# A change to a kernel

A Trainium2 kernel in raw Bass. Each change is traced through the code before it is run; then its result is given, and at the end why.

## The inputs

From the reference program:

~~~python
D_MODEL = 1024
BATCH = 1
SEQ = 256
DEPTH = 2
N_A_LAYERS = DEPTH // 2
N_B_LAYERS = DEPTH - N_A_LAYERS
A_CHUNK = 128
A_GROUPS = 8
A_WIDTH = 2 * D_MODEL
A_GROUP_DIM = A_WIDTH // A_GROUPS
B_HEADS = 16
B_HEAD_DIM = D_MODEL // B_HEADS
B_BLOCK = 256
B_TOPK = 3
B_QCHUNK = 32
N_EXPERTS = 64
TOP_K = 8
N_GROUPS = 8
TOPK_GROUPS = 4
EXPERT_DIM = 256
SHARED_DIM = 256
ROUTED_SCALE = 2.5
MOE_ROW_BLOCK = 128
RMS_EPS = 1e-6
LN_EPS = 1e-5
NEG_INF = -1e30
POOL_GROUPS = 4
POOL_GROUP_DIM = 128
POOL_WIDTH = POOL_GROUPS * POOL_GROUP_DIM
POOL_WINDOWS = (2, 4, 8, 16)
LRU_HEADS = 10
LRU_HEAD_DIM = 128
LRU_WIDTH = LRU_HEADS * LRU_HEAD_DIM
CONV_WIDTH = 4
LRU_C = 8.0
D_FF = 2816
EPS = 1e-6
IN_WIDTH = POOL_WIDTH + 2 * LRU_WIDTH + 2 * D_MODEL
_drawn_inputs = setup_inputs
def setup_inputs(seed=0):
    out = dict(first_inputs(seed))
    for name, value in second_inputs(seed + 1).items():
        if name != "x":
            out[name + "_2"] = value
    return out
def setup_inputs(seed=0):
    import zlib
    import numpy as np
    out = dict(_drawn_inputs(seed))
    spreads = {}
    factors = {'norm_mix': 8.0,
     'norm_ffn': 2.809,
     'a_b_in': 8.0,
     'a_ln_g': 8.0,
     'a_ln_b': 8.0,
     'a_b_s': 8.0,
     'kv_norm': 8.0,
     'kv_ada_b': 8.0,
     'norm_ffn1_2': 4.689,
     'norm_mix_2': 3.841,
     'pool_b_2': 54.765,
     'conv_b_2': 3.251,
     'lru_b_a_2': 48.228,
     'lru_b_x_2': 24.067,
     'norm_ffn2_2': 5.632,
     'final_norm_2': 8.777}
    for name, (base, spread) in spreads.items():
        noise = np.random.default_rng([zlib.crc32(name.encode()), seed]).standard_normal(out[name].shape)
        drawn = base * np.exp(spread * noise) if base else spread * noise
        out[name] = __import__('jax').numpy.asarray(drawn.astype(out[name].dtype))
    for name, factor in factors.items():
        out[name] = (out[name] * factor).astype(out[name].dtype)
    return out
~~~

## The kernel

This version passes the check below. Parts that the changes do not touch are left out, as marked.

~~~python
from contextlib import ExitStack
import concourse.bass as bass
from concourse import mybir
from concourse.alu_op_type import AluOpType as ALU
ACT = mybir.ActivationFunctionType
AX = mybir.AxisListType
F32 = mybir.dt.float32
F32R = mybir.dt.float32r
BF16 = mybir.dt.bfloat16
I32 = mybir.dt.int32
D = 1024
S = 256
NE = 64
RMS_EPS = 1e-6
LN_EPS = 1e-5
NR = 10
NLOW = 7
NX = 9
NH = 5
NA = 3
LOOK = 2
SCR = 12800
MS = 7680
BUF = 28672
class Mark:
    def __init__(self, sem, value):
        self.sem = sem
        self.value = value
def flat(marks):
    out = []
    for m in marks:
        if isinstance(m, Mark):
            out.append(m)
        elif m is not None:
            out += flat(m)
    return out
class Queue:
    def __init__(self, sem):
        self.sem = sem
        self.ops = []
        self.told = 0
        self.seen = {}
    def do(self, build, *after, tell=True):
        top = {}
        for m in flat(after):
            if self.seen.get(m.sem.name, 0) < m.value:
                self.seen[m.sem.name] = m.value
                top[m.sem.name] = m
        self.ops.append(("op", list(top.values()), build, self.sem if tell else None))
        if tell:
            self.told += 1
            return Mark(self.sem, self.told)
        return None
    def dma(self, sem, count, out, in_, *after):
        self.do(lambda e: e.dma_start(out, in_).then_inc(sem, 16), *after, tell=False)
        return Mark(sem, 16 * count)
    def blk(self, build, *waits, tell=None, note=False):
        self.ops.append(("op", list(waits), build, self.sem if note else tell))
        if note:
            self.told += 1
            return Mark(self.sem, self.told)
        return None
    def loop(self, count, body):
        self.ops, keep = [], self.ops
        body()
        self.ops, inner = keep, self.ops
        self.ops.append(("loop", count, inner))
    def when(self, reg, value, body):
        self.ops, keep = [], self.ops
        body()
        self.ops, inner = keep, self.ops
        self.ops.append(("when", reg, value, inner))
    def step(self):
        self.ops.append(("step",))
    def restart(self):
        self.ops.append(("restart",))
    def replay(self, e):
        self.r = None
        self._replay(e, self.ops)
    def _replay(self, e, ops):
        for op in ops:
            if op[0] == "op":
                for w in op[1]:
                    if isinstance(w, Mark):
                        e.wait_ge(w.sem, w.value)
                    else:
                        e.wait_ge(w[0], self.r[w[1]])
                ins = op[2](e)
                if op[3] is not None:
                    ins.then_inc(op[3], 1)
            elif op[0] == "restart":
                if self.r is None:
                    self.r = {k: e.alloc_register(f"{self.sem.name}_{k}") for k in ("n1", "n2", "q", "g", "k")}
                e.reg_mov(self.r["n1"], 1)
                e.reg_mov(self.r["n2"], 2)
                e.reg_mov(self.r["q"], 0)
                e.reg_mov(self.r["g"], 1)
            elif op[0] == "step":
                r = self.r
                e.reg_alu(r["q"], r["n1"], 3, ALU.bitwise_and)
                e.reg_add(r["n1"], r["n1"], 1)
                e.reg_add(r["n2"], r["n2"], 1)
                e.reg_add(r["g"], r["n1"], 3)
                e.reg_alu(r["g"], r["g"], 2, ALU.logical_shift_right)
            elif op[0] == "loop":
                e.load(self.r["k"], op[1])
                with e.Fori(0, self.r["k"]):
                    self._replay(e, op[2])
            else:
                with e.If_eq(self.r[op[1]], op[2]):
                    self._replay(e, op[3])
def program(nc, I, out, upto=None, start=None):
    ctx = ExitStack()
    with ctx:
        _program(nc, ctx, I, out, upto, start)
def _program(nc, ctx, I, out, upto, start):
    def sb(name, shape, dt=F32):
        return ctx.enter_context(nc.sbuf_tensor("b_" + name, shape, dt))
    def sem(name):
        return ctx.enter_context(nc.semaphore("m_" + name))
    pe = Queue(sem("pe"))
    act = Queue(sem("act"))
    dve = Queue(sem("dve"))
    pool = Queue(sem("pool"))
    sp = Queue(sem("sp"))
    X = sb("x", [128, 2, D])
    MEM = sb("mem", [128, BUF])
    WH = sb("wh", [128, NH, 1024], F32R)
    WL = sb("wl", [128, NH, 1024], F32R)
    HH = sb("hh", [128, 8, S], F32R)
    HL = sb("hl", [128, 8, S], F32R)
    UH = sb("uh", [128, NA, 512], F32R)
    UL = sb("ul", [128, NA, 512], F32R)
    SA = sb("sa", [128, 2, 512])
    G1 = sb("g1", [128, D])
    G2 = sb("g2", [128, D])
    SC = MEM[:, BUF - SCR:BUF]
    MC = MEM[:, BUF - MS:BUF]
    IDN = sb("idn", [128, 128])
    ONE = sb("one", [128, 128])
    MB = sb("mb", [128, 128])
    LTR = sb("ltr", [128, 128])
    SL = sb("sl", [128, 128])
    SLI = sb("sli", [128, 128], I32)
    IDB = sb("idb", [128, 128], BF16)
    M0 = sb("m0", [128, 1])
    ZR = sb("zr", [128, 1])
    TH = sb("th", [128, 8])
    STK = sb("stk", [128, 3, 128])
    COL = sb("col", [128, 3, 128])
    AC = sb("ac", [128, 6, 8])
    SM = sb("sm", [128, 64])
    KC = sb("kc", [128, 160])
    PS = ctx.enter_context(nc.psum_tensor("psum", [128, 8, 512], F32))
    def bank(b):
        return PS[:, b, :]
    def f32(ap):
        return ap.bitcast(F32)
    def mm(o, l, r, start, stop, *after, tell=False):
        return pe.do(lambda e: e.matmul(o, l, r, start=start, stop=stop, skip_group_check=True),
                     *after, tell=tell)
    def transpose(o, i, *after, tell=False, start=True):
        k = i.shape[0]
        return pe.do(lambda e: e.matmul(o, i, IDN[0:k, 0:k], start=start, stop=True, is_transpose=True,
                                        skip_group_check=True), *after, tell=tell)
    def a_fn(o, i, fn, *after, bias=0.0, scale=1.0, accum=None):
        return act.do(lambda e: e.activation(o, i, fn, bias=bias, scale=scale, accum_out=accum)
                      if accum is not None else e.activation(o, i, fn, bias=bias, scale=scale), *after)
    def v_tt(o, a, b, op, *after):
        return dve.do(lambda e: e.tensor_tensor(o, a, b, op), *after)
    def v_ts(o, a, s1, s2, op0, op1, *after):
        return dve.do(lambda e: e.tensor_scalar(o, a, s1, s2, op0, op1), *after)
    def v_t1(o, a, s1, op0, *after):
        return dve.do(lambda e: e.tensor_scalar(o, a, s1, None, op0), *after)
    def v_stt(o, a, s, b, op0, op1, *after):
        return dve.do(lambda e: e.scalar_tensor_tensor(o, a, s, b, op0, op1), *after)
    def v_cs(o, a, b, init, *after):
        return dve.do(lambda e: e.tensor_tensor_scan(o, a, b, init, ALU.mult, ALU.add), *after)
    def v_cp(o, a, *after):
        return dve.do(lambda e: e.tensor_copy(o, a), *after)
    bank_free = [[] for _ in range(8)]
    sm_in = {}
    def load_small(q, name, o, i, *after):
        if name not in sm_in:
            sm_in[name] = [sem("in_" + name), 0]
        s = sm_in[name]
        s[1] += 1
        return q.dma(s[0], s[1], o, i, *after)
    def rows(ap):
        n = len(ap.shape)
        names = " ".join("abcd"[:n])
        return ap.rearrange(f"{names} -> ({names})").rearrange("(r p) -> r p", p=128)
# ... lines 193 to 203 left out
    for s, names in enumerate(stacks):
        r = 0
        for name, ap in names:
            v = rows(ap)
            n = v.shape[0]
            where[name] = (s, r)
            m = load_small(act, f"stk{s}", STK[r:r + n, s, :], v)
            r += n
        stk_in.append((m, r))
    def col(name, i):
        s, r = where[name]
        return COL[:, s, r + i:r + i + 1]
    def cols(name, i, n):
        s, r = where[name]
        return COL[:, s, r + i:r + i + n]
    k_one = dve.do(lambda e: e.memset(ONE[:], 1.0))
    k_idn = pool.do(lambda e: e.affine_select(IDN[:], ONE[:], pattern=[[-1, 128]], compare_op=ALU.is_equal,
                                              fill=0.0, base=0, channel_multiplier=1), k_one)
    k_z = dve.do(lambda e: e.memset(SA[:, 0, 0:128], 0.0))
    k_mb = pool.do(lambda e: e.affine_select(MB[:], SA[:, 0, 0:128], pattern=[[-1, 128]], compare_op=ALU.is_ge,
                                             fill=-8e30, base=0, channel_multiplier=1), k_z)
    k_ltr = pool.do(lambda e: e.affine_select(LTR[:], ONE[:], pattern=[[1, 128]], compare_op=ALU.is_gt,
                                              fill=0.0, base=0, channel_multiplier=-1), k_one)
    k_m0 = pool.do(lambda e: e.affine_select(M0[:], ONE[:, 0:1], pattern=[[0, 1]], compare_op=ALU.is_ge,
                                             fill=0.0, base=31, channel_multiplier=-1), k_one)
    k_sli = pool.do(lambda e: e.iota(SLI[:], [[0, 4], [1, 32]], base=0, channel_multiplier=0))
    k_sl = v_cp(SL[:], SLI[:], k_sli)
    k_idb = v_cp(IDB[:], IDN[:], k_idn)
    k_zr = dve.do(lambda e: e.memset(ZR[:], 0.0))
    a = v_cs(TH[:], ONE[:, 0:8], ONE[:, 0:8], 0.0, k_one)
    k_th = v_t1(TH[:], TH[:], 32.0, ALU.mult, a)
    col_m = []
    for s in range(3):
        m, r = stk_in[s]
        t = transpose(bank(s)[:, 0:r], STK[0:r, s, :], m, k_idn, tell=True)
# ... lines 239 to 241 left out
    SCOL = SM[:, 0:8]
    k_sc = a_fn(SCOL, cols("c", 0, 8), ACT.Silu, col_m[0])
    plan = []
    def up_src(w, c):
        return ("split", w.rearrange("(j p) f -> p j f", p=128)[:, :, 256 * c:256 * (c + 1)], 8)
    def down_src(w, c):
        return ("split", w[256 * c:256 * (c + 1), :].rearrange("(j p) f -> p j f", p=128), 2)
    def ada_src(w, c, j):
        return ("raw", w[128 * j:128 * (j + 1), 2048 * c:2048 * (c + 1)].unsqueeze(1), 1)
    class Tile:
        pass
    class Stream:
        def __init__(self):
            self.tiles = []
            self.freed = {}
            self.taken = 0
            self.halves = 0
            self.at = 0
            self.hfree = [[] for _ in range(NH)]
            self.pos = 0
            self.last = {}
            self.count = [0] * NR
            self.high = None
            self.sems = [sem(f"ring{i}") for i in range(NR)]
        def load(self):
            while len(self.tiles) < len(plan):
# ... lines 268 to 271 left out
                if pos >= top:
                    pos = 0
                old = self.last.get(pos)
                if old is not None and old not in self.freed:
                    return
# ... lines 277 to 310 left out
        def take(self, kind):
            self.load()
            self.split()
            t = self.tiles[self.taken]
            assert t.kind == kind, (t.kind, kind)
            self.taken += 1
            return t
        def done_half(self, t, k, mark):
            self.hfree[t.h[k][4]] = [mark]
        def done_raw(self, t, mark):
            self.freed[t.n] = [mark]
            self.load()
    W = Stream()
# ... lines 324 to 342 left out
    def up_tokens(t, b, ready, fresh=True):
# ... lines 344 to 359 left out
        return m
    def down(t, banks, uh, ul, ready, first, last):
        marks = [None] * 4
        for k in range(2):
# ... lines 364 to 377 left out
        return marks
    def up_rows(t, j0, banks, rh, rl, ready, first, last):
        marks = [None] * 4
        for k in range(2):
# ... lines 382 to 399 left out
    def u_slot():
        s = ucount[0] % NA
        ucount[0] += 1
        return s, UH[:, s, :], UL[:, s, :]
    SS = SM[:, 8:10]
    RR = SM[:, 10:12]
    DG = [SC[:, SCR - 256:SCR - 128], SC[:, SCR - 128:SCR]]
# ... lines 407 to 409 left out
    def rms(t):
        a = a_fn(SA[:].rearrange("p a b -> p (a b)"), X[:, t, :], ACT.Square, st["x"][t], sa_free, st["r_free"][t],
                 accum=SS[:, t:t + 1])
        sa_free[0] = sa_free[1] = [a]
        b = v_ts(SS[:, t:t + 1], SS[:, t:t + 1], 1.0 / D, RMS_EPS, ALU.mult, ALU.add, a)
        c = dve.do(lambda e: e.reciprocal(SS[:, t:t + 1], SS[:, t:t + 1]), b)
        return a_fn(RR[:, t:t + 1], SS[:, t:t + 1], ACT.Sqrt, c)
# ... lines 417 to 434 left out
    def split_h(marks, a_cols, b_cols, ready):
# ... lines 436 to 451 left out
        return [res[-2], res[-1]]
    def split_u(s, src, uh, ul, *after):
        h = a_fn(uh, src, ACT.Copy, after, ufree[s])
        l = v_tt(ul, src, f32(uh), ALU.subtract, h, ufree[s])
        return [h, l]
# ... lines 457 to 475 left out
    ROW = SC[:, SCR - 1280:SCR - 768]
    BR = SC[:, SCR - 768:SCR - 256]
    row_free = [[]]
    br_free = [[]]
    class Ada:
        def __init__(self, name, w, bias, c, then):
            self.srcs = [ada_src(w, c, j) for j in range(8)]
            self.bias = bias[2048 * c:2048 * (c + 1)]
            self.name, self.then, self.j = name, then, 0
        def step(self):
            j = self.j
            self.j += 1
            if j == 0:
                for g in range(4):
                    self.b = load_small(act, "bias", BR[32 * g:32 * g + 1, :],
                                        self.bias[512 * g:512 * (g + 1)].unsqueeze(0), br_free[0])
            t = W.take("raw")
            for g in range(4):
                m = mm(bank(2)[32 * g:32 * g + 1, :], SCOL[:, j:j + 1], t.ring[:, 512 * g:512 * (g + 1)],
                       j == 0, j == 7, t.here, k_sc, bank_free[2] if j == 0 else None, tell=g == 3)
            W.done_raw(t, m)
            if j == 7:
                r = []
                for g in range(4):
                    p = slice(32 * g, 32 * g + 1)
                    r.append(v_tt(ROW[p, :], bank(2)[p, :], BR[p, :], ALU.add, m, self.b, row_free[0]))
                bank_free[2] = [r[-1]]
                br_free[0] = [r[-1]]
                self.then(r)
    def row_to_cols(r, half, o, add=0.0, mul=None, extra=None):
# ... lines 506 to 519 left out
    def row_to_gate(r, half, o, extra=None):
        for q in range(2):
            p = 64 * half + 32 * q
            b = 2 + q
            m = mm(bank(b), ONE[p:p + 1, :], ROW[p:p + 1, :], True, True, r, k_one, bank_free[b], tell=True)
            v = a_fn(o[:, 512 * q:512 * (q + 1)], bank(b), ACT.Copy, m, extra)
            bank_free[b] = [v]
        row_free[0] = [m]
        return v
    A1, B1, A2, B2, A3, B3 = [AC[:, i, :] for i in range(6)]
    ac = {}
    def then_mix(i):
        def f(r):
            ac["b1"] = row_to_cols(r, 0, B1, extra=ac.get("read1"))
            ac["a1"] = row_to_cols(r, 1, A1, 1.0, cols("norm_mix", 8 * i, 8), extra=[ac.get("read1"), col_m])
        return f
    def then_g1(i):
        def f(r):
            ac["g1"] = row_to_gate(r, 0, G1, extra=ac.get("g1_read"))
            ac["b2"] = row_to_cols(r, 1, B2, extra=ac.get("read2"))
        return f
    def then_g2(i):
        def f(r):
            ac["a2"] = row_to_cols(r, 0, A2, 1.0, cols("norm_ffn", 8 * i, 8), extra=[ac.get("read2"), col_m])
            assert "g2_read" in ac
            ac["g2"] = row_to_gate(r, 1, G2, extra=ac["g2_read"])
        return f
    def then_kv(r):
        ac["b3"] = row_to_cols(r, 0, B3)
        ac["a3"] = row_to_cols(r, 1, A3, 1.0, cols("kv_norm", 0, 8), extra=col_m)
    def adas(i):
        w, b = I["ada_w"][i], I["ada_b"][i]
        return [Ada(f"m{i}", w, b, 0, then_mix(i)), Ada(f"g{i}", w, b, 1, then_g1(i)),
                Ada(f"f{i}", w, b, 2, then_g2(i))]
    ada0, ada1 = adas(0), adas(1)
    adakv = Ada("kv", I["kv_ada_w"], I["kv_ada_b"], 0, then_kv)
    def mixed(main, fill):
        out, f = [], 0
        for i, m in enumerate(main):
            out.append(("main", m))
            want = (i + 1) * len(fill) // len(main)
            while f < want:
                out.append(("fill", fill[f]))
                f += 1
        return out
    def gmlp():
# ... lines 566 to 575 left out
        V = SC[:, 0:4096].rearrange("p (t f) -> p t f", t=2)
        UT = SC[:, 4096:8192].rearrange("p (c s) -> p c s", c=16)
        T1 = SC[:, 8192:9216]
        T2 = SC[:, 9216:10240]
        WT = SC[:, 10240:11264]
        BS = G2[64:65, :]
        def emit():
# ... lines 583 to 615 left out
            for kind, x in seq:
# ... lines 617 to 619 left out
                if i < 8:
# ... lines 621 to 631 left out
                    if i == 7:
                        ac["g2_read"] = m
                        vn = []
                        for tt in range(2):
                            ST = SM[:, 16:40].rearrange("p (a b) -> p a b", a=4)
# ... lines 637 to 639 left out
                            MV = SM[:, 40 + 2 * tt:42 + 2 * tt]
# ... lines 641 to 697 left out
    def swiglu_plan(groups):
        n = len(groups)
        seq = []
        for i in range(n + 1):
            if i < n:
                seq += [("a", i, up_src(*groups[i][0])), ("b", i, up_src(*groups[i][1]))]
            if i > 0:
                seq.append(("d", i - 1, down_src(*groups[i - 1][2])))
        for _, _, s in seq:
            plan.append(s)
        return seq
    def swiglu(seq, n, hm, weigh=None):
        u = {}
        for kind, i, _ in seq:
# ... lines 712 to 738 left out
    def moe(l):
        def exp_src(w, e, k):
            if k == 2:
                return w[l, e].rearrange("(j p) f -> p j f", p=128)
            return w[l, e].rearrange("(j p) f -> p j f", p=128)
# ... lines 744 to 752 left out
        def area(n):
            at[0] += n
            return MC[:, at[0] - n:at[0]]
        X3 = [area(1024).bitcast(BF16).rearrange("p (t d) -> p t d", t=2) for _ in range(3)]
        D1 = area(1024)
        LG = D1[:, 0:256]
        GT = D1[:, 256:384].rearrange("p (t g k) -> p t g k", t=2, g=8)
        GE = D1[:, 384:512].rearrange("p (t g k) -> p t g k", t=2, g=8)
        M8 = D1[:, 512:640].rearrange("p (g k) -> p g k", k=8)
        TRI = D1[:, 640:704].rearrange("p (g k) -> p g k", g=8)
        ON8 = D1[:, 704:768]
        CT = D1[:, 256:704]
        SCO = area(128).rearrange("p (t e) -> p t e", t=2)
        CHF = area(128)
        CH = CHF.rearrange("p (t e) -> p t e", t=2)
        BI = area(64)
        GS = area(16).rearrange("p (t g) -> p t g", t=2)
        RK = area(16).rearrange("p (t g) -> p t g", t=2)
        GM = area(16).rearrange("p (t g) -> p t g", t=2)
        V8 = area(16).rearrange("p (t k) -> p t k", t=2)
        MR = area(128).rearrange("p (t e) -> p t e", t=2)
        WT2 = area(128).rearrange("p (t e) -> p t e", t=2)
        WD = area(128).rearrange("p (t e) -> p t e", t=2)
        W3 = area(192).bitcast(BF16).rearrange("p (t e c) -> p t e c", t=2, c=3)
        RNK = area(128).rearrange("p (t e) -> p t e", t=2)
        SW = area(2)
        CUR = area(2)
        WS = area(2)
        NBF = area(64)
        NBX = area(64).bitcast(I32)
        XM = area(256)
        XT = area(256)
        SG = area(64)
        HK = area(64)
        HT = area(64)
        PR = area(128).bitcast(BF16).rearrange("p (t s) -> p t s", t=2)
        assert at[0] <= MS - 256
        OH = UH[:, 0:2, :].rearrange("p a b -> p (a b)")
        OL = UL[:, 0:2, :].rearrange("p a b -> p (a b)")
        PTS = UH[:, 2, 0:256]
        sems = {k: sem(f"{k}_{l}") for k in ("PT", "C", "G", "Dd", "F", "E", "aS", "aT", "aP", "aH",
                                             "vP", "vW", "vH", "vM", "vX", "vL", "vR")}
        sPT, sC, sG, sD, sF, sE, aS, aT, aP, aH, vP, vW, vH, vM, vX, vL, vR = sems.values()
        def logits(hm):
            t = W.take("split")
            first = True
            for k in range(2):
                h, lo, mh, ml, _ = t.h[k]
                h3 = h.rearrange("p (j f) -> p j f", j=4)
                l3 = lo.rearrange("p (j f) -> p j f", j=4)
                for w3, mw, rs in ((h3, mh, (HH, HL)), (l3, ml, (HH,))):
                    for j in range(4):
                        for r in rs:
                            end = w3 is l3 and j == 3
                            m = mm(bank(7)[0:64, 0:256], w3[:, j, :], r[:, 4 * k + j, :], first, end and k == 1,
                                   mw, hm, bank_free[7] if first else None, tell=end)
                            first = False
                W.done_half(t, k, m)
            return m
        def route(m):
# ... lines 813 to 818 left out
            bank_free[7] = [s]
            bi = load_small(act, "rbias", BI, I["moe_bias"][l].unsqueeze(0).to_broadcast([128, 64]), free)
            ch = v_tt(CH, SCO, BI.unsqueeze(1).to_broadcast([128, 2, 64]), ALU.add, s, bi)
            one = dve.do(lambda e: e.memset(ON8, 1.0), free)
            tri = pool.do(lambda e: e.affine_select(TRI, ON8.rearrange("p (g k) -> p g k", g=8),
                                                    pattern=[[1, 8], [-1, 8]], compare_op=ALU.is_gt, fill=0.0,
                                                    base=0, channel_multiplier=0), one)
            for g in range(16):
                m = dve.do((lambda g: lambda e: e.max(M8[:, g, :], CHF[:, 8 * g:8 * g + 8]))(g), ch)
            gs = v_tt(GS.rearrange("p t g -> p (t g)").unsqueeze(2), M8[:, :, 0:1], M8[:, :, 1:2], ALU.add, m)
            mine = GS.unsqueeze(3).to_broadcast([128, 2, 8, 8])
            other = GS.unsqueeze(2).to_broadcast([128, 2, 8, 8])
            a = v_tt(GT, other, mine, ALU.is_gt, gs)
            b = v_tt(GE, other, mine, ALU.is_equal, gs)
            c = v_tt(GE, GE, TRI.unsqueeze(1).to_broadcast([128, 2, 8, 8]), ALU.mult, b, tri)
            d = v_tt(GT, GT, GE, ALU.add, a, c)
            r = dve.do(lambda e: e.tensor_reduce(RK, GT, AX.X, ALU.add), d)
# ... lines 836 to 854 left out
            for tt in range(2):
                w = v_ts(WT2[:, tt, :], WT2[:, tt, :], SW[:, tt:tt + 1], 2.5, ALU.mult, ALU.mult, rc)
            r = v_stt(RNK, bank(7)[:, 128:256].rearrange("p (t e) -> p t e", t=2), 1000.0, MR, ALU.add, ALU.mult,
                      m, q)
            r = v_t1(RNK, RNK, -1000.0, ALU.add, r)
            c = v_tt(CT[0:1, :].rearrange("p (e i) -> p e i", i=7),
                     bank(7)[0:1, 256:320].unsqueeze(2).to_broadcast([1, 64, 7]),
                     TH[0:1, 0:7].unsqueeze(1).to_broadcast([1, 64, 7]), ALU.is_gt, m, d, x2, k_th)
            bank_free[7] = [c]
            c = dve.do(lambda e: e.tensor_reduce(NBF[0:1, :], CT[0:1, :].rearrange("p (e i) -> p e i", i=7), AX.X,
                                                 ALU.add), c)
            nb = v_cp(NBX[0:1, :], NBF[0:1, :], c)
            w1 = v_cp(W3[:, :, :, 0:1], WT2.unsqueeze(3), w)
            w2 = v_tt(WD, WT2, W3[:, :, :, 0:1].rearrange("p t e c -> p t (e c)"), ALU.subtract, w1)
            w3 = v_cp(W3[:, :, :, 1:2], WD.unsqueeze(3), w2)
            w4 = v_tt(W3[:, :, :, 2:3], WD.unsqueeze(3), W3[:, :, :, 1:2], ALU.subtract, w3)
            return [r], nb, [w4]
        def x_parts(c):
            out = []
            for tt in range(2):
                r = RR[:, tt:tt + 1]
                a = act.do((lambda tt, r: lambda e: e.activation(X3[0][:, tt, :], X[:, tt, :], ACT.Copy, scale=r))(tt, r),
                           st["rms"][tt], st["x"][tt], st["scr"])
                b = v_stt(D1, X[:, tt, :], r, X3[0][:, tt, :], ALU.mult, ALU.subtract, a, c, out)
                d = a_fn(X3[1][:, tt, :], D1, ACT.Copy, b)
                f = v_tt(X3[2][:, tt, :], D1, X3[1][:, tt, :], ALU.subtract, d)
                out = [f]
            st["r_free"] = [[b, a], [b, a]]
            return [f, d]
        def blocks(rank, nb, w3, xp):
            def pe_g(after=()):
                for j in range(8):
                    for tt in range(2):
                        for c in range(3):
                            i = 3 * tt + c
                            pe.blk((lambda j, tt, c, i: lambda e: e.matmul(
                                bank(5)[:, 32 * j:32 * j + 32], X3[c][:, tt, 128 * j:128 * (j + 1)],
                                PR[:, tt, 0:32], start=i == 0, stop=i == 5, skip_group_check=True))(j, tt, c, i),
                                *(after if i == 0 and j == 0 else ()), tell=sG if i == 5 and j == 7 else None)
            def pe_f():
                for tt in range(2):
                    for n in range(2):
                        for k, o in enumerate((OH, OL)):
                            last = tt == 1 and n == 1 and k == 1
                            pe.blk((lambda tt, n, o, k: lambda e: e.matmul(
                                bank(2 * tt + n), PTS[:, 128 * tt:128 * (tt + 1)], o[:, 512 * n:512 * (n + 1)],
                                start=False, stop=k == 1, skip_group_check=True))(tt, n, o, k),
                                *(((vL, "n1"), (aP, "n1")) if tt == 0 and n == 0 and k == 0 else ()),
                                tell=sF if last else None)
            def pe_body(e, tg, td, last, final):
                for tt in range(2):
                    pe.blk((lambda tt: lambda en: en.matmul(
                        bank(5)[:, 256 + 128 * tt:384 + 128 * tt], PR[:, tt, :], IDB[:], start=True, stop=True,
                        skip_group_check=True))(tt), *(((vP, "n1"), (aP, "n1"), (vX, "n1")) if tt == 0 else ()))
                for tt in range(2):
                    pe.blk((lambda tt: lambda en: en.matmul(
                        bank(6)[:, 64:67], PR[:, tt, :], W3[:, tt, e, :], start=tt == 0, stop=tt == 1,
                        skip_group_check=True))(tt), tell=sPT if tt == 1 else None)
                gu = MEM[:, 2048 * tg.slot:2048 * (tg.slot + 2)].rearrange("p (a k) -> p a k", a=2)
                for j in range(8):
                    for c in range(4):
                        pe.blk((lambda j, c: lambda en: en.matmul(
                            bank(4)[32 * c:32 * c + 32, 0:128].rearrange("p (a f) -> p a f", a=2),
                            XT[:, 32 * j:32 * j + 32], gu[:, :, 256 * j + 64 * c:256 * j + 64 * c + 64],
                            start=j == 0, stop=j == 7, skip_group_check=True))(j, c),
                            *((tg.here, tu_here(tg)) if j == 0 and c == 0 else ()),
                            tell=sC if j == 7 and c == 3 else None)
                if not final:
                    pe_g(((vP, "n2"),))
                for k in range(2):
                    pe.blk((lambda k: lambda en: en.matmul(
                        bank(6)[64 * k:64 * k + 64, 0:64], HK, IDN[:].rearrange("p (a k s) -> p a k s", a=2, k=2)[:, :, k, :],
                        start=True, stop=True, skip_group_check=True))(k),
                        *(((vH, "n1"),) if k == 0 else ()), tell=sD if k == 1 else None)
                pe.when("q", 0, pe_f)
                for k in range(2):
                    for c in range(4):
                        end = k == 1 and c == 3
                        pe.blk((lambda k, c: lambda en: en.matmul(
                            bank(7)[32 * c:32 * c + 32, 0:256], HT[:, 32 * k:32 * k + 32],
                            td.ring[:, 1024 * k + 256 * c:1024 * k + 256 * c + 256], start=k == 0, stop=k == 1,
                            skip_group_check=True))(k, c),
                            *((td.here, (aT, "n1"), (vL, "n1")) if k == 0 and c == 0 else ()),
                            tell=sE if end else None)
                if last:
                    m = pe.blk(lambda en: en.matmul(bank(6)[0:1, 256:257], IDB[:, 0:1], IDB[:, 0:1], start=True,
                                                    stop=True, skip_group_check=True), note=True)
                    for t in (tg, tg.up, td):
                        W.done_raw(t, m)
                pe.step()
            def tu_here(tg):
                return tg.up.here
            def act_body(final):
                act.blk(lambda en: en.activation(SG, bank(4)[:, 0:64], ACT.Silu), (sC, "n1"), tell=aS)
                act.blk(lambda en: en.activation(HT, bank(6)[:, 0:64], ACT.Copy), (sD, "n1"), tell=aT)
                def variant(q):
                    def f():
                        p = slice(32 * q, 32 * q + 32)
                        w = (sPT, "n1") if final else (vX, "n2")
                        if q == 0:
                            act.blk(lambda en: en.activation(PTS, bank(5)[:, 256:512], ACT.Copy, scale=M0[:]),
                                    w, (sF, "g"), tell=aP)
                        else:
                            act.blk(lambda en: en.activation(PTS[p, :], bank(5)[p, 256:512], ACT.Copy), w, tell=aP)
                        for c in range(4):
                            act.blk((lambda c: lambda en: en.activation(
                                OH[p, 256 * c:256 * c + 256], bank(7)[32 * c:32 * c + 32, 0:256], ACT.Copy))(c),
                                *(((sE, "n1"),) if c == 0 else ()), tell=aH if c == 3 else None)
                    return f
                for q in range(4):
                    act.when("q", q, variant(q))
                act.step()
            def dve_x():
                A = A2.unsqueeze(2).to_broadcast([128, 8, 32])
                B = B2.unsqueeze(2).to_broadcast([128, 8, 32])
                x3 = XM.rearrange("p (j s) -> p j s", j=8)
                return A, B, x3
            def dve_body(e, last, final):
                dve.blk(lambda en: en.tensor_reduce(WS[:, 0:1], bank(6)[:, 64:67], AX.X, ALU.add), (sPT, "n1"),
                        tell=vW)
                if not final:
                    cur = CUR.unsqueeze(2)
                    if last:
                        dve.blk(lambda en: en.tensor_copy(cur, RNK[:, :, e + 1:e + 2]), tell=vR)
                    else:
                        dve.blk(lambda en: en.tensor_scalar(CUR, CUR, -32.0, None, ALU.add), tell=vR)
                    for tt in range(2):
                        dve.blk((lambda tt: lambda en: en.tensor_scalar(
                            PR[:, tt, :], SL[:], CUR[:, tt:tt + 1], None, ALU.is_equal))(tt),
                            *(((vR, "n2"),) if tt == 0 else ()), tell=vP if tt == 1 else None)
                dve.blk(lambda en: en.scalar_tensor_tensor(HK, SG, WS[:, 0:1], bank(4)[:, 64:128], ALU.mult,
                                                           ALU.mult), (aS, "n1"), (vW, "n1"), tell=vH)
                if not final:
                    A, B, x3 = dve_x()
                    dve.blk(lambda en: en.tensor_tensor(x3, bank(5)[:, 0:256].rearrange("p (j s) -> p j s", j=8), A,
                                                        ALU.mult), (sG, "n2"), tell=vM)
                    dve.blk(lambda en: en.tensor_tensor(XT.rearrange("p (j s) -> p j s", j=8), x3, B, ALU.add),
                            (vM, "n2"), tell=vX)
                def variant(q):
                    def f():
                        p = slice(32 * q, 32 * q + 32)
                        for c in range(4):
                            dve.blk((lambda c: lambda en: en.tensor_tensor(
                                OL[p, 256 * c:256 * c + 256], bank(7)[32 * c:32 * c + 32, 0:256],
                                f32(OH[p, 256 * c:256 * c + 256]), ALU.subtract))(c),
                                *(((aH, "n1"),) if c == 0 else ()), tell=vL if c == 3 else None)
                    return f
                for q in range(4):
                    dve.when("q", q, variant(q))
                dve.step()
            for q in (pe, act, dve):
                q.restart()
            z1 = v_cp(OH, ZR[:].to_broadcast([128, 1024]), k_zr, ufree)
            z2 = v_cp(OL, ZR[:].to_broadcast([128, 1024]), k_zr, ufree)
            dve.blk(lambda en: en.tensor_copy(CUR.unsqueeze(2), RNK[:, :, 0:1]), *rank, z1, z2, tell=vR)
            for tt in range(2):
                dve.blk((lambda tt: lambda en: en.tensor_scalar(PR[:, tt, :], SL[:], CUR[:, tt:tt + 1], None,
                                                                ALU.is_equal))(tt), (vR, "n1"), k_sl,
                        tell=vP if tt == 1 else None)
            dve.blk(lambda en: en.tensor_copy(WS[:, 1:2], ZR[:]), tell=vL)
            act.blk(lambda en: en.activation(PTS, ZR[:].to_broadcast([128, 256]), ACT.Copy), k_zr, *flat(ufree), tell=aP)
            pe_g(((vP, "n1"), *xp, *w3, k_idb, *flat(bank_free[5])))
            A, B, x3 = dve_x()
            dve.blk(lambda en: en.tensor_tensor(x3, bank(5)[:, 0:256].rearrange("p (j s) -> p j s", j=8), A,
                                                ALU.mult), (sG, "n1"), tell=vM)
            dve.blk(lambda en: en.tensor_tensor(XT.rearrange("p (j s) -> p j s", j=8), x3, B, ALU.add),
                    (vM, "n1"), tell=vX)
            pe.do(lambda en: en.matmul(bank(6)[0:1, 256:257], IDB[:, 0:1], IDB[:, 0:1], start=True, stop=True,
                                       skip_group_check=True), k_idb, bank_free[4], bank_free[6], bank_free[7],
                  tell=False)
            for q in (pe, act, dve):
                q.do(lambda en: en.nop() , nb, k_m0, tell=False)
            for e in range(NE):
                tg = W.take("gate")
                tg.up = W.take("up")
                td = W.take("down")
                count = NBX[0:1, e:e + 1]
                pe.loop(count, lambda: pe_body(e, tg, td, False, False))
                act.loop(count, lambda: act_body(False))
                dve.loop(count, lambda: dve_body(e, False, False))
                final = e == NE - 1
                pe_body(e, tg, td, True, final)
                act_body(final)
                dve_body(e, True, final)
            pe_f()
            return pe.blk(lambda en: en.matmul(bank(6)[0:1, 256:257], IDB[:, 0:1], IDB[:, 0:1], start=True,
                                               stop=True, skip_group_check=True), note=True)
        def emit():
            marks = norm_transposed()
            hm = split_h(marks, A2, B2, [ac["a2"], ac["b2"]])
            m = logits(hm)
            t = W.take("split")
            a = up(t, 4, hm)
            rank, nb, w3 = route(m)
            t = W.take("split")
            b = up(t, 5, hm)
# ... lines 1051 to 1063 left out
            xp = x_parts(nb)
            m = blocks(rank, nb, w3, xp)
            ac["read2"] = m
            for i in range(8):
# ... lines 1068 to 1075 left out
    def attention():
# ... lines 1077 to 1086 left out
        QT = SC[:, 0:2048].rearrange("p (c s) -> p c s", c=8)
        KT = SC[:, 2048:4096].rearrange("p (c s) -> p c s", c=8)
        VV = SC[:, 4096:6144].rearrange("p (t f) -> p t f", t=2)
        PP = SC[:, 6144:6912].rearrange("p (a s) -> p a s", a=2)
        PT = SC[:, 6912:7680].rearrange("p (a s) -> p a s", a=2)
        OT = SC[:, 7680:9728].rearrange("p (c s) -> p c s", c=8)
        MX = SM[:, 44:60]
        def emit():
# ... lines 1095 to 1130 left out
            def scores(h):
                r = slice(64 * (h % 2), 64 * (h % 2) + 64)
                c = h // 2
                b = h % 2
                o = bank(b)
                mm(o[:, 0:128], QT[r, c, 0:128], KT[r, c, 0:128], True, False, evq, evk, bank_free[b])
                mm(o[:, 128:384], QT[r, c, 128:256], KT[r, c, 0:256], False, False)
                mm(o[:, 0:128], IDN[:], MB[:], False, False, k_mb)
                return mm(o[:, 256:384], IDN[:], MB[:], False, True, tell=True)
# ... lines 1140 to 1163 left out
            def tposes(h, y):
                b = h % 2
                o = bank(2 + b)
                for k in range(3):
                    m = transpose(o[:, 128 * k:128 * (k + 1)], PP[:, b, 128 * k:128 * (k + 1)], y,
                                  bank_free[2 + b], tell=k == 2)
                pfree[b] = [m]
                e = a_fn(PT[:, b, :], o[:, 0:384], ACT.Copy, m, tfree[b])
                bank_free[2 + b] = [e]
                return e
            def values(h, e):
                b = 4 + h % 2
                r = slice(64 * (h % 2), 64 * (h % 2) + 64)
                c = h // 2
                o = bank(b)
                p = PT[:, h % 2, :]
                mm(o[r, 0:128], VV[:, 0, 64 * h:64 * h + 64], p[:, 0:128], True, True, e, evk, bank_free[b])
                mm(o[r, 128:256], VV[:, 0, 64 * h:64 * h + 64], p[:, 128:256], False, False)
                m = mm(o[r, 128:256], VV[:, 1, 64 * h:64 * h + 64], p[:, 256:384], False, True, tell=True)
                tfree[h % 2] = [m]
                v = v_cp(OT[r, c, :], o[r, 0:256], m, free)
                bank_free[b] = [v]
                om.append(v)
# ... lines 1187 to 1224 left out
    D_FF = 2816
    NG = D_FF // 256
    def ffn(l, gain, wu, wd):
        groups = [((wu, i), (wu, NG + i), (wd, i)) for i in range(NG)]
        seq = swiglu_plan(groups)
        def emit():
            marks = norm_transposed()
            hm = split_h(marks, cols(gain, 8 * l, 8), None, col_m)
            m = swiglu(seq, NG, hm)
            residual(m, [4, 5, 6, 7], None, None, 0.5)
        return emit
    def hybrid(l):
# ... lines 1237 to 1247 left out
        for _, _, s in seq:
            plan.append(s)
        def chunks(a, n):
            return SC[:, a:a + 256 * n].rearrange("p (c s) -> p c s", c=n)
        VC, RG, IG, T, GE = [chunks(2560 * i, 10) for i in range(5)]
        G = chunks(0, 16)
        PB = [G1[:, 0:272], G1[:, 272:544]]
        PL = G2[:].rearrange("p (c s) -> p c s", c=4)
        MX = SA
# ... lines 1257 to 1273 left out
                    def w(j):
                        return col("conv_w", 40 * l + 10 * j + c)
# ... lines 1276 to 1428 left out
    INV = KC[:, 0:16]
    CS = KC[:, 16:36]
    CH2 = KC[:, 36:56]
    k_inv = None
    def consts():
        a = v_cs(INV, ONE[:, 0:16], ONE[:, 0:16], 0.0, k_one)
        inv = dve.do(lambda e: e.reciprocal(INV, INV), a)
        L = cols("lam", 0, 20)
# ... lines 1437 to 1476 left out
        def _(e):
            pe.replay(e)
        @block.scalar
        def _(e):
            act.replay(e)
        @block.vector
        def _(e):
            dve.replay(e)
        @block.gpsimd
        def _(e):
            pool.replay(e)
        @block.sync
        def _(e):
            sp.replay(e)
_INS = [
# ... lines 1492 to 1498 left out
def kernel(**inputs):
# ... lines 1500 to 1505 left out
    for name in _INS:
        a = _np.ascontiguousarray(inputs[name])
        arrays[f"in_{name}_dram"] = a
        args[name] = nc.dram_tensor(f"in_{name}_dram", a.shape, _mybir.dt.from_np(a.dtype),
                                    kind="ExternalInput").ap()
    out = nc.dram_tensor("out_0_dram", (1, S, D), F32, kind="ExternalOutput").ap()
# ... lines 1512 to 1515 left out
~~~

## The check

Each version is built for the chip and then run in the instruction-level simulator with its race detector on. The run must end, and the outputs must be finite and agree with the reference within bounds. A version can fail by a data race, a semaphore race, a deadlock, NaN or inf, wrong values, a read of memory that it has not written, or a refusal by the build. The simulator fills memory that was never written with NaN and refuses most reads of bytes that still belong to an earlier tile. The race detector takes semaphore waits and drains, with what follows from them, as order. Queue order serves between TensorE's matmuls and transposes, except in the row-tile case below; on another engine it does not order a compute instruction's write after an earlier compute instruction's read, whatever the distance. It also counts as data races, when nothing orders them, two engines on one PSUM bank and 32-partition quadrant, reads included; two matmuls from different row tiles of one tiling mode into one bank and quadrant; and two Pool instructions in which different Q7 cores both read or both write the same 16 partitions, the cores being counted from each operand's start partition. A wait on an engine's compute instruction covers its earlier compute instructions. Most reads of SBUF or PSUM bytes last written under another tensor's name are refused, padding included.

## Change 1, to the kernel above

~~~diff
--- before.py
+++ after.py
@@ -65,11 +65,19 @@
         body()
         self.ops, inner = keep, self.ops
         self.ops.append(("loop", count, inner))
-    def when(self, reg, value, body):
+    def when(self, reg, value, body, otherwise=None, less=False):
         self.ops, keep = [], self.ops
         body()
-        self.ops, inner = keep, self.ops
-        self.ops.append(("when", reg, value, inner))
+        self.ops, inner = [], self.ops
+        if otherwise:
+            otherwise()
+        self.ops, outer = keep, self.ops
+        self.ops.append(("when", reg, value, inner, outer, less))
+    def one_of_four(self, reg, body):
+        self.when(reg, 2, lambda: self.when(reg, 0, body(0), body(1)),
+                  lambda: self.when(reg, 2, body(2), body(3)), less=True)
+    def hold(self, *waits):
+        self.ops.append(("hold", list(waits)))
     def step(self):
         self.ops.append(("step",))
     def restart(self):
@@ -88,6 +96,10 @@
                 ins = op[2](e)
                 if op[3] is not None:
                     ins.then_inc(op[3], 1)
+            elif op[0] == "hold":
+                for w in op[1]:
+                    e.wait_ge(w[0], self.r[w[1]])
+                e.reg_mov(self.r["k"], 0)
             elif op[0] == "restart":
                 if self.r is None:
                     self.r = {k: e.alloc_register(f"{self.sem.name}_{k}") for k in ("n1", "n2", "q", "g", "k")}
@@ -107,8 +119,11 @@
                 with e.Fori(0, self.r["k"]):
                     self._replay(e, op[2])
             else:
-                with e.If_eq(self.r[op[1]], op[2]):
+                with (e.If_lt if op[5] else e.If_eq)(self.r[op[1]], op[2]):
                     self._replay(e, op[3])
+                if op[4]:
+                    with e.Else():
+                        self._replay(e, op[4])
 def program(nc, I, out, upto=None, start=None):
     ctx = ExitStack()
     with ctx:
@@ -144,6 +159,7 @@
     SLI = sb("sli", [128, 128], I32)
     IDB = sb("idb", [128, 128], BF16)
     M0 = sb("m0", [128, 1])
+    C32 = sb("c32", [128, 4])
     ZR = sb("zr", [128, 1])
     TH = sb("th", [128, 8])
     STK = sb("stk", [128, 3, 128])
@@ -229,6 +245,8 @@
     k_sli = pool.do(lambda e: e.iota(SLI[:], [[0, 4], [1, 32]], base=0, channel_multiplier=0))
     k_sl = v_cp(SL[:], SLI[:], k_sli)
     k_idb = v_cp(IDB[:], IDN[:], k_idn)
+    a = dve.do(lambda e: e.memset(C32[:, 0:2], -32.0))
+    k_c32 = dve.do(lambda e: e.memset(C32[:, 2:4], 0.0))
     k_zr = dve.do(lambda e: e.memset(ZR[:], 0.0))
     a = v_cs(TH[:], ONE[:, 0:8], ONE[:, 0:8], 0.0, k_one)
     k_th = v_t1(TH[:], TH[:], 32.0, ALU.mult, a)
@@ -790,9 +808,10 @@
         OH = UH[:, 0:2, :].rearrange("p a b -> p (a b)")
         OL = UL[:, 0:2, :].rearrange("p a b -> p (a b)")
         PTS = UH[:, 2, 0:256]
-        sems = {k: sem(f"{k}_{l}") for k in ("PT", "C", "G", "Dd", "F", "E", "aS", "aT", "aP", "aH",
+        sems = {k: sem(f"{k}_{l}") for k in ("PT", "C", "G", "Dd", "F", "E", "aS", "aT", "aP", "aH0", "aH1", "aH2", "aH3",
                                              "vP", "vW", "vH", "vM", "vX", "vL", "vR")}
-        sPT, sC, sG, sD, sF, sE, aS, aT, aP, aH, vP, vW, vH, vM, vX, vL, vR = sems.values()
+        sPT, sC, sG, sD, sF, sE, aS, aT, aP, aH0, aH1, aH2, aH3, vP, vW, vH, vM, vX, vL, vR = sems.values()
+        aH = [aH0, aH1, aH2, aH3]
         def logits(hm):
             t = W.take("split")
             first = True
@@ -882,15 +901,15 @@
             st["r_free"] = [[b, a], [b, a]]
             return [f, d]
         def blocks(rank, nb, w3, xp):
-            def pe_g(after=()):
-                for j in range(8):
+            def pe_g(after=(), js=range(8)):
+                for j in js:
                     for tt in range(2):
                         for c in range(3):
                             i = 3 * tt + c
                             pe.blk((lambda j, tt, c, i: lambda e: e.matmul(
                                 bank(5)[:, 32 * j:32 * j + 32], X3[c][:, tt, 128 * j:128 * (j + 1)],
                                 PR[:, tt, 0:32], start=i == 0, stop=i == 5, skip_group_check=True))(j, tt, c, i),
-                                *(after if i == 0 and j == 0 else ()), tell=sG if i == 5 and j == 7 else None)
+                                *(after if i == 0 and j == js[0] else ()), tell=sG if i == 5 and j == 7 else None)
             def pe_f():
                 for tt in range(2):
                     for n in range(2):
@@ -920,12 +939,14 @@
                             *((tg.here, tu_here(tg)) if j == 0 and c == 0 else ()),
                             tell=sC if j == 7 and c == 3 else None)
                 if not final:
-                    pe_g(((vP, "n2"),))
+                    pe_g(((vP, "n2"),), range(5))
                 for k in range(2):
                     pe.blk((lambda k: lambda en: en.matmul(
                         bank(6)[64 * k:64 * k + 64, 0:64], HK, IDN[:].rearrange("p (a k s) -> p a k s", a=2, k=2)[:, :, k, :],
                         start=True, stop=True, skip_group_check=True))(k),
                         *(((vH, "n1"),) if k == 0 else ()), tell=sD if k == 1 else None)
+                if not final:
+                    pe_g((), range(5, 8))
                 pe.when("q", 0, pe_f)
                 for k in range(2):
                     for c in range(4):
@@ -959,11 +980,25 @@
                         for c in range(4):
                             act.blk((lambda c: lambda en: en.activation(
                                 OH[p, 256 * c:256 * c + 256], bank(7)[32 * c:32 * c + 32, 0:256], ACT.Copy))(c),
-                                *(((sE, "n1"),) if c == 0 else ()), tell=aH if c == 3 else None)
+                                *(((sE, "n1"),) if c == 0 else ()), tell=aH[c])
                     return f
-                for q in range(4):
-                    act.when("q", q, variant(q))
+                act.one_of_four("q", variant)
                 act.step()
+            def pick(*after):
+                pool.hold(*after)
+                for tt in range(2):
+                    pool.blk((lambda tt: lambda en: en.tensor_scalar(PR[:, tt, :], SL[:], CUR[:, tt:tt + 1], None,
+                                                                     ALU.is_equal))(tt), tell=vP if tt else None)
+            def pool_body(e, last, final):
+                if not final:
+                    cur = CUR.unsqueeze(2)
+                    if last:
+                        pool.blk(lambda en: en.tensor_tensor(cur, RNK[:, :, e + 1:e + 2], C32[:, 2:4].unsqueeze(2),
+                                                             ALU.add), (sPT, "n1"), tell=vR)
+                    else:
+                        pool.blk(lambda en: en.tensor_tensor(CUR, CUR, C32[:, 0:2], ALU.add), (sPT, "n1"), tell=vR)
+                    pick((vR, "n2"))
+                pool.step()
             def dve_x():
                 A = A2.unsqueeze(2).to_broadcast([128, 8, 32])
                 B = B2.unsqueeze(2).to_broadcast([128, 8, 32])
@@ -972,16 +1007,6 @@
             def dve_body(e, last, final):
                 dve.blk(lambda en: en.tensor_reduce(WS[:, 0:1], bank(6)[:, 64:67], AX.X, ALU.add), (sPT, "n1"),
                         tell=vW)
-                if not final:
-                    cur = CUR.unsqueeze(2)
-                    if last:
-                        dve.blk(lambda en: en.tensor_copy(cur, RNK[:, :, e + 1:e + 2]), tell=vR)
-                    else:
-                        dve.blk(lambda en: en.tensor_scalar(CUR, CUR, -32.0, None, ALU.add), tell=vR)
-                    for tt in range(2):
-                        dve.blk((lambda tt: lambda en: en.tensor_scalar(
-                            PR[:, tt, :], SL[:], CUR[:, tt:tt + 1], None, ALU.is_equal))(tt),
-                            *(((vR, "n2"),) if tt == 0 else ()), tell=vP if tt == 1 else None)
                 dve.blk(lambda en: en.scalar_tensor_tensor(HK, SG, WS[:, 0:1], bank(4)[:, 64:128], ALU.mult,
                                                            ALU.mult), (aS, "n1"), (vW, "n1"), tell=vH)
                 if not final:
@@ -997,20 +1022,18 @@
                             dve.blk((lambda c: lambda en: en.tensor_tensor(
                                 OL[p, 256 * c:256 * c + 256], bank(7)[32 * c:32 * c + 32, 0:256],
                                 f32(OH[p, 256 * c:256 * c + 256]), ALU.subtract))(c),
-                                *(((aH, "n1"),) if c == 0 else ()), tell=vL if c == 3 else None)
+                                (aH[c], "n1"), tell=vL if c == 3 else None)
                     return f
-                for q in range(4):
-                    dve.when("q", q, variant(q))
+                dve.one_of_four("q", variant)
                 dve.step()
-            for q in (pe, act, dve):
+            for q in (pe, act, dve, pool):
                 q.restart()
             z1 = v_cp(OH, ZR[:].to_broadcast([128, 1024]), k_zr, ufree)
             z2 = v_cp(OL, ZR[:].to_broadcast([128, 1024]), k_zr, ufree)
-            dve.blk(lambda en: en.tensor_copy(CUR.unsqueeze(2), RNK[:, :, 0:1]), *rank, z1, z2, tell=vR)
-            for tt in range(2):
-                dve.blk((lambda tt: lambda en: en.tensor_scalar(PR[:, tt, :], SL[:], CUR[:, tt:tt + 1], None,
-                                                                ALU.is_equal))(tt), (vR, "n1"), k_sl,
-                        tell=vP if tt == 1 else None)
+            pool.blk(lambda en: en.tensor_tensor(CUR.unsqueeze(2), RNK[:, :, 0:1], C32[:, 2:4].unsqueeze(2), ALU.add),
+                     *rank, k_c32, k_sl, tell=vR)
+            pick((vR, "n1"))
+            dve.do(lambda en: en.nop(), z1, z2, tell=False)
             dve.blk(lambda en: en.tensor_copy(WS[:, 1:2], ZR[:]), tell=vL)
             act.blk(lambda en: en.activation(PTS, ZR[:].to_broadcast([128, 256]), ACT.Copy), k_zr, *flat(ufree), tell=aP)
             pe_g(((vP, "n1"), *xp, *w3, k_idb, *flat(bank_free[5])))
@@ -1022,7 +1045,7 @@
             pe.do(lambda en: en.matmul(bank(6)[0:1, 256:257], IDB[:, 0:1], IDB[:, 0:1], start=True, stop=True,
                                        skip_group_check=True), k_idb, bank_free[4], bank_free[6], bank_free[7],
                   tell=False)
-            for q in (pe, act, dve):
+            for q in (pe, act, dve, pool):
                 q.do(lambda en: en.nop() , nb, k_m0, tell=False)
             for e in range(NE):
                 tg = W.take("gate")
@@ -1032,10 +1055,12 @@
                 pe.loop(count, lambda: pe_body(e, tg, td, False, False))
                 act.loop(count, lambda: act_body(False))
                 dve.loop(count, lambda: dve_body(e, False, False))
+                pool.loop(count, lambda: pool_body(e, False, False))
                 final = e == NE - 1
                 pe_body(e, tg, td, True, final)
                 act_body(final)
                 dve_body(e, True, final)
+                pool_body(e, True, final)
             pe_f()
             return pe.blk(lambda en: en.matmul(bank(6)[0:1, 256:257], IDB[:, 0:1], IDB[:, 0:1], start=True,
                                                stop=True, skip_group_check=True), note=True)
~~~

### Trace

1. The diff, hunk by hunk.
 - `when` gains `otherwise` and `less`. `one_of_four` and `hold` are new.
 - `_replay` handles "hold" (waits, then `reg_mov(self.r["k"], 0)`) and `If_lt`/`Else`.
 - `C32` [128,4] is added, filled by two DVE memsets, with mark `k_c32`.
 - `aH` becomes `aH0..aH3`, three more semaphores per MoE call.
 - `pe_g` takes `js`. In `pe_body` it is split 0..4 and 5..7 around the HK matmuls (banks 5 and 6).
 - ACT increments `aH[c]` per copy, and DVE waits `aH[c]` per subtraction (bank 7, OH, OL).
 - `pick` and `pool_body` move the CUR and PR work from DVE to Pool (`vR`, `vP`, RNK, SL).
 - The prologue has Pool write CUR and PR, and a DVE nop waits z1, z2. Pool joins restart, nop, loop and last body.

2. Recorder. `when` saves `keep`, records the body into `inner`, then `otherwise` into `outer`, then restores. `pe.when("q", 0, pe_f)` leaves `op[4]` empty, so no Else is emitted. `one_of_four`: q=0 takes lt 2, eq 0, body 0; q=1 takes Else, body 1; q=2 and q=3 take the outer Else. `step` sets q = n1 & 3 before n1 grows, so blocks 1,2,3,4,5 have q = 0,1,2,3,0. Exactly one variant runs per block.

3. Space. The large tensors: X 8192, MEM 114688, WH+WL 40960, HH+HL 16384, UH+UL 12288, SA 4096, G1+G2 8192, giving 204800. The small ones: six of 512 (3072), IDB 256, M0+ZR 8, TH 32, STK+COL 3072, AC 192, SM 256, KC 640, giving 7528. The printed total is 212328 bytes against about 208 KiB, or about 212,800. C32 adds 16, or 32 if padded, and padding M0 and ZR to 32 adds 56 more. It fits by about 400 bytes.

4. Operands on Pool. Everything touched (CUR, RNK, C32, SL, PR) is SBUF, so the no-PSUM rule for GpSimd holds. Shapes: `cur` [128,2,1], `RNK[:, :, e+1:e+2]` [128,2,1], `C32[:, 2:4].unsqueeze(2)` [128,2,1]. The `tensor_scalar` reads fp32 and writes bf16 0/1 through a [128,1] pointer scalar. All operands start at partition 0, so each Q7 core keeps its own 16 partitions. RNK + 0.0 and CUR + (-32) match the old values.

5. First reads on Pool. C32: two DVE memsets, and `k_c32` marks the second, which covers the first. The prologue add waits `*rank, k_c32, k_sl`, so RNK, C32 and SL are written. CUR and PR lie in MC; could an earlier occupant still be read? RNK sits in the same scratch and its DVE mark follows the route chain, so Pool inherits what DVE waited for up to there. Parts of `route` are left out, but the order gained by `rank` is at least that of RNK's own write.

6. vR and vP counts. Prologue: vR=1, `pick((vR,"n1"))` needs 1, vP=1. Block 1: the add makes vR=2, the hold needs n2=2, vP=2. Block n: vR=n+1, vP=n+1. PE's `pe_g` in block n needs vP n+1, and the next body needs n1=n+1. In the final body neither Pool nor `pe_g` acts. The counts agree.

7. Is CUR overwritten while the previous `tensor_scalar` reads it? Pool's queue alone would not order that. The add waits `(sPT, "n1")`; PE tells sPT n only after its body waited vP n, which the second `tensor_scalar` of the previous pick raised. For PR: block n's readers are the earlier `pe_g` and the matmuls up to sPT n, all earlier on PE, and Pool writes after sPT n. Ordered both ways. The read of CUR after the add waits vR in `hold`.

8. Split `pe_g`. `js[0]` is 0 or 5; the second call has no waits but follows on PE. sG is told only at j=7, once per block. Bank 5 columns 0:256 are read by DVE after sG n2, and ACT reads columns 256:512 after vX n2, later still. The HK matmuls wait vH, which needs aS (from sC) and vW (from sPT), neither depending on sG. DVE issues WS, HK, then the sG wait, so no cycle. XT is rewritten after sG n2, after the sC matmuls in PE order.

9. Removed DVE lines. HK still waits `(vW, "n1")`, so WS is ready. The old vP wait also covered DVE's bank 6 read on PE; now `(vH, "n1")` before the HK matmuls, PE's next writes to bank 6, covers it, since vH is later on DVE. ACT writes OH after sE, which follows.

10. aH per chunk. ACT copies quadrant c of bank 7, then DVE reads quadrant c while ACT is in c+1. Different quadrants of one bank do not collide, by the Trainium skill on PSUM. Each `aH[c]` rises once per block, and DVE waits n1. OL chunk 0 at q=0: aH0 comes after ACT's `(sF, "g")` wait, so `pe_f`'s reads are done. PE reuses bank 7 after vL, which comes after aH3.

11. Pool control. The nop waits nb before `e.load(self.r["k"], ...)`, so NBX is written. `hold` then sets `k` to 0 inside `Fori(0, self.r["k"])`. Does that end Pool's loop early? With an expert of 65 to 96 tokens the count is 2; if `Fori` compares against the live register, Pool would skip trip 2, vP would fall one short and PE would wait for ever. If `Fori` takes its bound at entry, nothing changes. The printed lines do not say which; `k` is reloaded before each loop. This remains an open risk of a hang.

12. Other work queued on Pool. Weight loading inside `load` and `split` is left out; a weight DMA placed on Pool would now wait behind MoE blocks. `sp` exists as a separate queue, but its use there is unseen.

13. Weighing. No data race, miscount or space fault shows in the printed lines. The riskiest new access is Pool's rewrite of CUR and PR while PE reads PR; `(sPT, "n1")` on the add, followed by the `hold`, closes it. The clobbered `k` would be a deadlock, but only under builder behaviour that is not shown. The forecast is a pass, with deadlock the main alternative.

Verdict before the run: it passes the check (chance of passing: 66 in 100).

### Result

The version deadlocked.

~~~text
DeadlockException: Deadlock detected!
simulate(): machine quiescent with 44 timeline(s) still parked — deadlock:
  core 0 I-17069: parked on SemWait { wait: SyncWait { sync_type: semaphore, id: 132, ant_name: Some("m_vP_0"), wait_mode: sem_ge_reg, wait_value: None, wait_reg: Some("PE_m_pe_n2") }, receive_overhead_ns: 29 }
  core 
~~~

## Trying a fix

Step 11 found this: PE's parked wait, `m_vP_0` against `PE_m_pe_n2`, is the `(vP, "n2")` wait of `pe_g`, starved once Pool's loop ends early on the zeroed `k`. `hold` needs a register no loop reads; on Pool, `g` serves only `step`, which recomputes it. The message's tail is cut.

~~~diff
--- before.py
+++ after.py
@@ -100,5 +100,5 @@
                 for w in op[1]:
                     e.wait_ge(w[0], self.r[w[1]])
-                e.reg_mov(self.r["k"], 0)
+                e.reg_mov(self.r["g"], 0)
             elif op[0] == "restart":
                 if self.r is None:
~~~

With `k` intact, Pool makes as many trips as PE, ACT and DVE, so vP reaches n2 in every block but the final one. No register, semaphore or byte is added, and `step` rebuilds `g` from n1 before anything could use it. What remains is Pool work in left-out lines, such as loads queued ahead of a block that frees their slot, or a race after the point where this run stopped. These weigh less than the closed fault. Chance of passing: 83 in 100.

The patched version passed the check.

The run confirms that the deadlock is gone once `hold` leaves `k` alone; the patched version was not run on a chip. The patch cures the fault: Pool's waits, increments and work stay as the change meant them, and no order is added or overlap given up. A register of its own for `hold` would serve as well, and would keep `g` free for a later use on Pool.

## Why change 1 failed

The rule, taken from the code and the failing and passing runs, is that a register passed as `Fori`'s bound must keep its value while the loop runs. Before the change no op inside a loop body wrote `k`; only `e.load(self.r["k"], op[1])`, ahead of each loop, did. A chip would likely be harmed too, since the register write is part of the program and starves the same semaphore wait; not run there.

The trace in hindsight. Step 11 found the exact place and the right chain. It then left it as "an open risk", and step 13 set it aside as "builder behaviour that is not shown". What was missing was weight: the bound is handed over as a register, `reg_mov` writes that register, and no printed line copies it. An unprotected write to a live loop bound deserved the main forecast, although the printed lines alone did not prove that `Fori` rereads it.

Step 6, "The counts agree", assumed equal trip counts on Pool and PE, which step 11 itself put in doubt. The "one short" of step 11 holds for one expert with a count of 2; the missed trips add up over the experts. Pool's counts go by its own blocks, so after a skipped trip it goes on to the next expert's work and still raises vP; PE starves only once Pool has made its last pick.

In step 5 the single mark in `rank` was trusted for the scratch's earlier readers; part of that chain is left out, and the patched version keeps the same prologue. Step 12's worry about other work queued on Pool did not bear out: the patched version leaves that work where it was and passes.

To carry over. When code inside a register-bounded loop writes a register, directly or through a helper, check that this register is not the loop's bound; if it is, count the trips of each engine with the overwritten value.
